# Two-layer hybrid of retention, compressed sparse attention and a gated recurrence

A Trainium2 kernel in Tile, and a series of changes to it. Each change is traced through the code, then its result is given.

For each of two layers the kernel projects 512 tokens with split float32r matmuls, runs a retention branch, an attention branch with compressed keys and a gated linear recurrence, and mixes their outputs through an output projection. No instruction is issued while the layer code runs: each engine call is recorded as an `Op`, with its dependencies found in `add` from overlapping rows and columns of buffers. `forward` then plans start times from `cost`, `lag` and the free slots of each tag, and `emit` issues the calls sorted by planned start. Every physical tile is allocated once under its own tag, and Tile derives the semaphores from the order in which the calls are emitted. TensorE accumulates into PSUM banks of the tags `A`, `M`, `S`, `T` and `O`, which ScalarE and VectorE read back.

## The inputs

The reference program's inputs, by name, type and shape:

~~~text
x: float32 [1, 512, 1024]
w_in: float32 [2, 1024, 3352]
w_out: float32 [2, 1024, 1024]
ln_g: float32 [2, 1024]
ln_b: float32 [2, 1024]
nsa_cmp_pos: float32 [2, 2, 32, 64]
nsa_cmp_w: float32 [2, 2, 2048, 64]
lru_conv_w: float32 [2, 4, 256]
lru_conv_b: float32 [2, 256]
lru_w_a: float32 [2, 4, 64, 64]
lru_b_a: float32 [2, 256]
lru_w_x: float32 [2, 4, 64, 64]
lru_b_x: float32 [2, 256]
lru_lambda: float32 [2, 256]
~~~

## The kernel

This version passes the check below. Parts that the changes do not touch are left out, as marked.

~~~python
import math
from contextlib import ExitStack
import numpy as np
import concourse.bass as bass
import concourse.tile as tile
from concourse import mybir
from concourse._compat import with_exitstack
F32 = mybir.dt.float32
F32R = mybir.dt.float32r
AF = mybir.ActivationFunctionType
ALU = mybir.AluOpType
AX = mybir.AxisListType
PSUM = bass.MemoryType.PSUM
P = 128
D = 1024
S = 512
DEPTH = 2
D_IN = 3352
KT = D // P
NT = S // P
RH = 4
HD = 64
NH = 8
N_CMP = 31
CMP_PAIRS = 16
CMP_L, CMP_ST = 32, 16
NEG = -1.0e30
LN_EPS = 1e-5
ALPHA = (2.0 * DEPTH) ** 0.25
TOKS = [1, 2, 0, 3]
_SPLIT = dict(rq=(0, 256), rk=(256, 512), rv=(512, 768), rg=(768, 1024), nq=(1024, 1536),
# ... lines 32 to 34 left out
def _cols(*names):
    out = []
    for n in names:
        lo, hi = _SPLIT[n]
        out.extend(range(lo, hi))
    return out
CHUNKS = [
# ... lines 42 to 55 left out
PERM = np.array([c for _, cols in CHUNKS for c in cols])
WOFF = {}
_o = 0
for _n, _c in CHUNKS:
    WOFF[_n] = (_o, len(_c))
    _o += len(_c)
C_MASK, C_MASKC, C_ANY, C_COS, C_SIN, C_DQ, C_DQ2, C_DV, C_ID, C_TRI = (
    0, 896, 1024, 1025, 1153, 1281, 1297, 1313, 1329, 1457)
C_N = 1585
# ... lines 65 to 83 left out
        c[:, C_DQ + 4 * i:C_DQ + 4 * i + 4] = 0.5 * e
        c[:, C_DQ2 + 4 * i:C_DQ2 + 4 * i + 4] = e * e
        c[:, C_DV + 4 * i:C_DV + 4 * i + 4] = (HD ** -0.5) / e
    c[:, C_ID:C_ID + P] = np.eye(P)
    c[:, C_TRI:C_TRI + P] = (p[:, None] <= f[None, :])
    return c.astype(np.float32)
LAG = dict(PE=dict(PE=0, DVE=196, ACT=197), DVE=dict(PE=202, DVE=127, ACT=128, POOL=155),
           ACT=dict(PE=281, DVE=152, ACT=148, POOL=170), POOL=dict(PE=203, DVE=60, ACT=75, POOL=100))
LAG_DMA = 2010.0
BEGIN = 600.0
ROUNDS = 6
COLD = 6827.0
TURN = 130.0
GRAIN = 8
DMA_RATE = 360.0
BANKS = dict(A=3, M=1, S=2, T=1, O=1)
PBUFS = 7
WARM = 9
NORM = [["AG", "AG", "VV", "VV"], ["AG", "AG", "VV", "VV"]]
LOCKS = True
K_ORDER = [0, 1, 6, 7, 2, 3, 4, 5]
W_HALVES = [0, 1]
WRAW = 2
WBUFS = 4
SCALE = "GGVV"
W_ENG = "GGGG"
SEED = 174
NOISE = 300.0
B_ATT = 50e3
B_LRU = 0.0
B_RET = 0.0
B_NG = 0.0
class Ref:
    def __init__(self, buf, chain=()):
        self.buf, self.chain = buf, chain
    def _then(self, name, *a, **k):
        return Ref(self.buf, self.chain + ((name, a, k),))
    def __getitem__(self, ix):
        return self._then("__getitem__", ix)
    def rearrange(self, *a, **k):
        return self._then("rearrange", *a, **k)
    def bitcast(self, *a):
        return self._then("bitcast", *a)
    def to_broadcast(self, *a):
        return self._then("to_broadcast", *a)
    def view(self, slot=None):
        ap = self.buf.pool.slots[self.buf.slot if slot is None else slot]
        for name, a, k in self.chain:
            ap = getattr(ap, name)(*a, **k)
        return ap
class Slots:
    def __init__(self, slots, tag):
        self.turns = tag in BANKS
        self.tag, self.slots, self.free, self.made, self.next = tag, slots, [], 0, 0
    def buf(self):
        self.made += 1
        return Ref(Buf(self, self.made - 1))
class Buf:
    def __init__(self, pool, at):
        self.pool, self.at, self.slot, self.users, self.left, self.last = pool, at, None, 0, 0, 0.0
        self.writes, self.reads, self.seen = [], [], {}
class Op:
    def __init__(self, eng, call, cost, table, lock, ix):
        self.eng, self.call, self.cost, self.table, self.lock, self.ix = eng, call, cost, table, lock, ix
        self.after, self.before, self.bufs = set(), [], set()
        self.start = self.end = 0.0
class Engine:
    def __init__(self, plan, name, queue):
        self.plan, self.name, self.queue = plan, name, queue
    def __getattr__(self, what):
        f = getattr(self.queue, what)
        def record(*args, **kw):
            refs = lambda xs: [x for x in xs if isinstance(x, Ref)]
            writes = refs(args[:1]) + refs([kw.get("accum_out")])
            reads = refs(args[1:]) + refs(v for k, v in kw.items() if k != "accum_out")
            def call():
                at = lambda x: x.view() if isinstance(x, Ref) else x
                return f(*[at(x) for x in args], **{k: at(v) for k, v in kw.items()})
            table = None
            if what == "activation":
                func = args[2]
                table = {AF.Sqrt: "sqrt", AF.Exp: "exp", AF.Tanh: "exp"}.get(func)
            self.plan.add(self.name, call, self.cost(what, args, kw), reads, writes, table, self.locks(what, args, kw))
        return record
    def locks(self, what, args, kw):
        at = lambda x: x.view(0) if isinstance(x, Ref) else x
        if self.name == "POOL":
            return True
        if self.name != "DVE":
            return False
        big = [at(x) for x in args[1:] if isinstance(x, Ref) and int(np.prod(at(x).shape[1:])) > 1]
        big += [at(v) for k, v in kw.items() if isinstance(v, Ref) and k not in ("accum_out", "scalar1", "scalar2")]
        sbuf = [x for x in big if x.space != PSUM]
        if len(sbuf) > 1:
            return True
        return what in ("tensor_copy", "tensor_scalar", "memset") and len(sbuf) == len(big) and at(args[0]).space != PSUM
    def together(self, *products):
        def call():
            for out, lhsT, rhs, kw in products:
                self.queue.matmul(out.view(), lhsT.view(), rhs.view(), **kw)
        cost = self.cost("matmul", products[0][:3], {}) + 102.0 * (len(products) - 1)
        self.plan.add(self.name, call, cost, [r for x in products for r in x[1:3]], [x[0] for x in products], None, False)
    def cost(self, what, args, kw):
        at = lambda x: x.view(0) if isinstance(x, Ref) else x
        size = lambda x: int(np.prod(x.shape[1:]))
        in_psum = lambda x: x.space == PSUM
        row = lambda x: x.offset // x.ap[0][0]
        out = at(args[0])
        n = size(out)
        if self.name == "SP":
            return max(475.0, out.nbytes() / DMA_RATE)
        if self.name == "PE":
            if what == "transpose":
                return 0.87 * at(args[1]).shape[0]
            m = size(at(args[1]))
            if at(args[2]).dtype == F32R:
                return max(0.4465 * n + 4.0, 0.86 * m)
            return max(1.8 * n, 1.73 * m)
        src = [at(x) for x in args[1:] if isinstance(x, Ref)]
        psum = any(in_psum(x) for x in src)
        moved = any(row(x) != row(out) for x in src)
        if self.name == "ACT":
            aps = any(isinstance(kw.get(k), Ref) for k in ("bias", "scale"))
            return (52 if psum else 93) + 0.833 * n + 93 * aps + 93 * ("accum_out" in kw) + 16 * moved
        n = max([n] + [size(x) for x in src])
        if self.name == "POOL":
            if kw.get("op") == ALU.pow:
                return 268 + 243.0 * n
            if what == "memset":
                return 60 + 0.5 * n
            return 230 + 0.863 * n if what == "tensor_scalar" else 120 + 2.2 * n
        if what == "reciprocal":
            return 60 + 6.3 * n
        if what == "tensor_tensor_scan":
            return 2.21 * n
        if what in ("tensor_copy", "tensor_scalar", "memset") and not psum and not in_psum(out):
            return 67 + 0.521 * n + 62 * (len(src) - 1) + 93 * moved
        return 70 + 1.042 * n + 93 * moved + (8 if what == "tensor_tensor_reduce" else 0)
class Plan:
    ENGINES = ("PE", "DVE", "ACT", "POOL", "SP")
    def __init__(self, nc):
        self.ops, self.cells, self.bias = [], {}, 0.0
        queues = (nc.tensor, nc.vector, nc.scalar, nc.gpsimd, nc.sync)
        self.engines = [Engine(self, e, q) for e, q in zip(self.ENGINES, queues)]
    def touched(self, ref):
        ap = ref.view(0)
        key = (tuple(map(tuple, ap.ap)), ap.offset, ap.space == PSUM)
        if key not in self.cells:
            (stride, count), *free = key[0]
            first, at = divmod(ap.offset, stride)
            cells = np.array([at])
            for st, n in free:
                cells = np.unique((cells[:, None] + st * np.arange(n)).ravel())
            if ap.space == PSUM:
                cells = np.arange(512)
                first, count = 0, P
            rows = sum(1 << q for q in range(first // 32, (first + count - 1) // 32 + 1))
            self.cells[key] = rows, sum(1 << int(c) for c in np.unique(cells // GRAIN))
        return self.cells[key]
    def add(self, eng, call, cost, reads, writes, table, lock):
        op = Op(eng, call, cost, table, lock and LOCKS, len(self.ops))
        for r in reads:
            q, m = self.touched(r)
            op.after.update(o for o, q2, m2 in r.buf.writes if q & q2 and m & m2)
        for r in writes:
            q, m = self.touched(r)
            op.after.update(o for o, q2, m2 in r.buf.writes + r.buf.reads if q & q2 and m & m2)
        for r in reads:
            r.buf.reads.append((op, *self.touched(r)))
        for r in writes:
            b, (q, m) = r.buf, self.touched(r)
# ... lines 255 to 260 left out
        for o in op.after:
            o.before.append(op)
        op.bias = self.bias
        self.ops.append(op)
    @staticmethod
    def release(op):
        return LAG_DMA if op.eng == "SP" else 200.0
    @staticmethod
    def lag(a, b):
        if a.eng == "SP":
            return LAG_DMA
        return LAG[a.eng].get(b.eng, 150.0)
# ... lines 273 to 285 left out
    def forward(self, prio):
# ... lines 287 to 289 left out
        for op in self.ops:
            op.wait, op.known = len(op.after), 0.0
        ready = {e: [] for e in self.ENGINES}
        free = dict.fromkeys(self.ENGINES, BEGIN)
# ... lines 294 to 298 left out
        def place(op):
            t = 0.0
            for b in op.bufs:
                if b.slot is None:
                    if b.pool.next != b.at or not b.pool.free:
                        return None
                    t = max(t, min(b.pool.free)[0])
                t = max([t] + [end + TURN for e, end in b.seen.items() if e != op.eng])
            return t
# ... lines 308 to 350 left out
    def backward(self):
# ... lines 352 to 368 left out
        ports = self.end
        ready = {e: [op for op in self.ops if op.eng == e and not wait[op]] for e in self.ENGINES}
        start = {}
        while len(start) < len(self.ops):
# ... lines 373 to 380 left out
            start[op] = free[op.eng] = best[0][0] - op.cost
            ports = start[op] if op.lock else ports
            ready[op.eng].remove(op)
            for b in op.bufs:
                if b.pool.turns and op.eng != "PE":
                    b.seen[op.eng] = start[op]
            for o, lag in pred[op]:
                known[o] = min(known[o], start[op] - lag)
                wait[o] -= 1
                if not wait[o]:
                    ready[o.eng].append(o)
        return start
    def emit(self):
        for op in sorted(self.order, key=lambda op: (op.start, op.ix)):
            op.call()
@with_exitstack
def hybrid_kernel(ctx: ExitStack, tc: tile.TileContext, xt_d, xn_d, w_in_d, w_out_d, gb_d, cmpw_d, cmpp_d, lruw_d,
# ... lines 398 to 400 left out
    T, V, A, G, Q = plan.engines
    pool = ctx.enter_context(tc.tile_pool(name="sb", bufs=1))
    dpool = ctx.enter_context(tc.tile_pool(name="dr", bufs=1, space=bass.MemoryType.DRAM))
    psum = ctx.enter_context(tc.tile_pool(name="ps", bufs=1, space=PSUM))
    kinds = {}
    def sb(shape, tag, bufs=1, dt=F32, where=pool):
        if tag not in kinds:
            names = [f"{tag}_{i}" for i in range(bufs)]
            kinds[tag] = Slots([where.tile(shape, dt, tag=n, name=n) for n in names], tag)
        return kinds[tag].buf()
    def bank(tag):
        return sb([P, 512], tag, BANKS[tag], where=psum)
    con = sb([P, C_N], "con")
    Q.dma_start(con, const_d)
    ident = con[:, C_ID:C_ID + P]
    mhalf = sb([P, 4], "mhalf")
    G.memset(mhalf, -0.5)
    kz = sb([P, 2, 2, P], "kz")
    z = [sb([P, 2, P], f"z{i}") for i in range(2)]
    V.memset(kz[:, 0, 0, :], 0.0)
    for t in z:
        G.memset(t, 0.0)
    zt = bank("T")
    for i in range(WARM):
        T.matmul(zt[:, :P], kz[:, 0, 0, :], kz[:, 0, 0, :], start=i == 0, stop=i == WARM - 1)
    V.memset(kz[:, 0, 1, :], 0.0)
    V.memset(kz[:, 1, :, :], 0.0)
    pc = sb([P, 4, P], "pc", 1, F32R)
    G.memset(pc.bitcast(F32)[2 * 32:], 0.0)
    XH = sb([P, KT, S], "XH", dt=F32R)
    XL = sb([P, KT, S], "XL", dt=F32R)
    BIG = 4 * S + 64 + 2 * CMP_PAIRS * HD
    def split(hi, lo, src, eng=None):
        A.activation(hi, src, AF.Copy)
        (eng or V).tensor_sub(lo, src, hi.bitcast(F32))
    chunks = []
    for l in range(DEPTH):
        for name, _ in CHUNKS:
            o, n = WOFF[name]
            chunks.append((l, name, w_in_d[l, :, KT * o:KT * (o + n)], n))
        for c in range(4):
            chunks.append((l, f"o{c}", w_out_d[l, :, KT * 256 * c:KT * 256 * (c + 1)], 256))
    parts = {}
    def weights(l, name):
        if (l, name) not in parts:
            cl, cname, src, n = chunks[len(parts)]
            assert (cl, cname) == (l, name), (l, name)
            s3 = src.rearrange("p (k n) -> p k n", k=KT)
            first = len(parts) == 0
            got = {}
            for h in W_HALVES:
                r = slice(4 * h, 4 * h + 4)
                raw = sb([P, 4, 280], "wr", WRAW)[:, :, :n]
                hi = sb([P, 4, 280], "wh", WBUFS, F32R)[:, :, :n]
                lo = sb([P, 4, 280], "wl", WBUFS, F32R)[:, :, :n]
                if first:
                    for k in range(4):
                        u = slice(k, k + 1)
                        Q.dma_start(raw[:, u, :], s3[:, r, :][:, u, :])
                        load_x(slice(4 * h + k, 4 * h + k + 1))
                        A.activation(hi[:, u], raw[:, u], AF.Copy)
                        (G if k % 2 else V).tensor_sub(lo[:, u], raw[:, u], hi.bitcast(F32)[:, u])
                else:
                    Q.dma_start(raw, s3[:, r, :])
                    for q in range(2):
                        u = slice(2 * q, 2 * q + 2)
                        A.activation(hi[:, u], raw[:, u], AF.Copy)
                        (G if W_ENG[2 * h + q] == "G" else V).tensor_sub(lo[:, u], raw[:, u], hi.bitcast(F32)[:, u])
                got[h] = (hi, lo)
            parts[(l, name)] = [(got[k // 4][0][:, k % 4, :], got[k // 4][1][:, k % 4, :]) for k in range(KT)]
        return parts[(l, name)]
    xstage = sb([P, BIG], "Y")[:, :KT * S].rearrange("p (k t) -> p k t", k=KT)
    def load_x(r):
        Q.dma_start(xstage[:, r, :], xt_d[r].rearrange("k p t -> p k t"))
        for k in range(r.start, r.stop):
            split(XH[:, k, :], XL[:, k, :], xstage[:, k, :])
    def proj_t(w, m, out):
        c = slice(m * P, (m + 1) * P)
        for n, k in enumerate(K_ORDER):
            hi, lo = w[k]
            T.matmul(out, hi[:, c], XH[:, k, :], start=(n == 0), stop=False)
            T.matmul(out, hi[:, c], XL[:, k, :], start=False, stop=False)
            T.matmul(out, lo[:, c], XH[:, k, :], start=False, stop=(n == KT - 1))
    def proj_n(w, tiles, order=K_ORDER):
        for n, k in enumerate(order):
            hi, lo = w[k]
            for i, out in tiles:
                t = slice(i * P, i * P + P)
                T.matmul(out, XH[:, k, t], hi, start=(n == 0), stop=False)
                T.matmul(out, XH[:, k, t], lo, start=False, stop=False)
                T.matmul(out, XL[:, k, t], hi, start=False, stop=(n == KT - 1))
    x_resid = xn_d
    for l in range(DEPTH):
# ... lines 494 to 527 left out
        V.tensor_scalar(ab, lam, -1.0, None, op0=ALU.mult)
        V.tensor_scalar(rl, ab, 0.0, None, op0=ALU.max)
        V.tensor_tensor(ab, ab, lam, op=ALU.max)
        A.activation(e_, ab, AF.Exp, scale=-1.0)
        V.tensor_scalar(s_, e_, 2.0, None, op0=ALU.add)
        V.reciprocal(s_, s_)
        V.tensor_tensor(s_, s_, e_, op=ALU.mult)
        V.tensor_tensor(s2, s_, s_, op=ALU.mult)
        V.tensor_scalar(acc, s2, 1.0 / 19, 1.0 / 17, op0=ALU.mult, op1=ALU.add)
        for q in (15, 13, 11, 9, 7, 5, 3, 1):
            V.tensor_tensor(acc, acc, s2, op=ALU.mult)
            V.tensor_scalar(acc, acc, 1.0 / q, None, op0=ALU.add)
        V.tensor_tensor(acc, acc, s_, op=ALU.mult)
        V.tensor_scalar(acc, acc, 2.0, None, op0=ALU.mult)
        V.tensor_tensor(acc, acc, rl, op=ALU.add)
        V.tensor_scalar(c1, acc, -4.0, None, op0=ALU.mult)
        V.tensor_scalar(c2, acc, 2.0, None, op0=ALU.mult)
        hb = sb([P, 2, 2], "hb")
        V.tensor_scalar(hb, lp[:, :, 5:7], 0.5, None, op0=ALU.mult)
        kst = sb([P, 2, 2, 2 * S + 32], "K", dt=F32R)
        kf = kst.bitcast(F32)
        w = weights(l, "nk")
        for b in range(2):
            ps = bank("A")
            proj_t(w, b, ps)
            for g in range(2):
                me = slice(HD * g, HD * g + HD)
                ot = slice(HD * (1 - g), HD * (1 - g) + HD)
                src = ps[me].rearrange("p (j t) -> p j t", j=NT)
                c = slice(S + 32, 2 * S + 32) if b else slice(0, S)
                def at(half, part, ap):
                    v = ap[half, g, part, c].rearrange("p (j t) -> p j t", j=NT)
                    return v if b else v[:, ::-1, :]
                A.activation(at(me, 0, kst), src, AF.Copy)
                V.tensor_sub(at(me, 1, kst), src, at(me, 0, kf))
                A.activation(kst[ot, g, 0, c], kf[me, g, 0, c], AF.Copy)
                V.tensor_copy(kst[ot, g, 1, c], kf[me, g, 1, c])
        qst = sb([P, NH, S], "Q", dt=F32R)
        qf = qst.bitcast(F32)
        def queries(half):
            w = weights(l, f"nq{half}")
            for m in range(2):
                ps = bank("A")
                proj_t(w, m, ps)
                h = 4 * half + 2 * m
                A.activation(qst[0:HD, h, :], ps[0:HD], AF.Copy)
                V.tensor_sub(qst[HD:, h, :], ps[0:HD], qf[0:HD, h, :])
                A.activation(qst[HD:, h + 1, :], ps[HD:], AF.Copy)
                V.tensor_sub(qst[0:HD, h + 1, :], ps[HD:], qf[HD:, h + 1, :])
        queries(0)
        vcs = sb([P, 2, 2 * HD], "vcs", dt=F32R)
        G.memset(vcs.bitcast(F32)[2 * 32:], 0.0)
        w = weights(l, "cmp")
        for i in range(2):
            ps = bank("A")
            proj_t(w, i, ps)
            for g in range(2):
                src = ps[HD * g:HD * g + HD]
                A.activation(kt2[i][0:HD, S * g:S * g + S], src, AF.Copy)
                V.tensor_copy(kt2[i][HD:, S * g:S * g + S - 1], kt2[i][0:HD, S * g + 1:S * g + S])
                G.memset(kt2[i][HD:, S * g + S - 1:S * g + S], 0.0)
        queries(1)
        pcs = [bank("M")[0:HD, :65], bank("T")[HD:, :65]]
        for m in range(CMP_PAIRS):
            T.together(*[(pcs[i], wc[i][:, m, :], kt2[i][:, 2 * m:2 * m + 64 * CMP_ST + 1:CMP_ST],
                          dict(start=(m == 0), stop=(m == CMP_PAIRS - 1))) for i in range(2)])
        for i in range(2):
            cs = sb([HD, 65], "cs", 2)
            A.activation(cs, pcs[i], AF.Copy)
            V.tensor_scalar(cs[:, :64], cs[:, :64], cs[:, 64:65], None, op0=ALU.add)
            if i == 0:
                c3 = cs[:, :64].rearrange("p (g n) -> p g n", g=2)
                A.activation(kst[:HD, :, 0, S:S + 32], c3, AF.Copy)
                V.tensor_sub(kst[:HD, :, 1, S:S + 32], c3, kf[:HD, :, 0, S:S + 32])
                for part in range(2):
                    V.tensor_copy(kst[HD:, :, part, S:S + 32], kf[:HD, :, part, S:S + 32])
            else:
                V.memset(cs[:, N_CMP:64:32], 0.0)
                pv = bank("M")
# ... lines 607 to 609 left out
                for r in range(2):
                    A.activation(vcs[32 * r:32 * r + 32, :, 0:HD], p3, AF.Copy)
                for r in range(2):
                    V.tensor_sub(vcs[32 * r:32 * r + 32, :, HD:], p3, vcs.bitcast(F32)[0:32, :, 0:HD])
        Y = sb([P, BIG], "Y")[:, :KT * S].rearrange("p (k t) -> p k t", k=KT)
        def ret_proj():
# ... lines 616 to 620 left out
            for half, nm in enumerate(("rq", "rk")):
                wr = weights(l, nm)
                for i in range(NT):
# ... lines 624 to 634 left out
                    G.tensor_tensor(r4[:, :, 0, :], t1[:, :, 0, :], t2[:, :, 0, :], op=ALU.subtract)
                    G.tensor_tensor(r4[:, :, 1, :], t1[:, :, 1, :], t2[:, :, 1, :], op=ALU.add)
            wr = weights(l, "rv")
            for i in range(NT):
# ... lines 639 to 650 left out
        def retention():
            for n in range(NT):
# ... lines 653 to 672 left out
                for h in range(RH):
                    T.matmul(py[:, h * HD:h * HD + HD], sm_[:, h, :], rv[n][:, h, :], start=(h == 0),
                             stop=(h == RH - 1 and n == 0))
                if n:
                    for a in range(2):
                        T.matmul(py[:, a * P:a * P + P], rqt[:, a, :], z[(n - 1) % 2][:, a, :], start=False, stop=(a == 1))
                if n < NT - 1:
                    pz = bank("M")
# ... lines 681 to 683 left out
                    for e in range(2):
                        hp, d = slice(HD * e, HD * e + HD), slice(HD * e, HD * e + HD)
                        z3 = pz[hp, :256].rearrange("p (a d) -> p a d", a=2)[:, :, d]
                        if n == 0:
                            V.tensor_copy(z[0][hp, :, d], z3)
                        else:
                            V.tensor_tensor(z[n % 2][hp, :, d], z3, z[(n - 1) % 2][hp, :, d], op=ALU.add)
                st = sb([P, 4, 6], "rst", 2)
                mv = sb([P, 4, 2], "rmv", 2)
                yn = sb([P, 4, HD], "ryn", 1)
                yf = yn.rearrange("p h d -> p (h d)")
                A.activation(yf, py[:, :256], AF.Copy)
                for h in range(RH):
                    V.bn_stats(st[:, h, :], yn[:, h, :])
# ... lines 698 to 700 left out
                V.tensor_tensor(rs, mv[:, :, 1], con[:, C_DQ2 + 4 * n:C_DQ2 + 4 * n + 4], op=ALU.mult)
                V.tensor_scalar(rs, rs, LN_EPS, None, op0=ALU.add)
                G.tensor_tensor(rs, rs, mhalf, op=ALU.pow)
                V.tensor_tensor(rs, rs, con[:, C_DQ + 4 * n:C_DQ + 4 * n + 4], op=ALU.mult)
                for h in range(RH):
                    V.tensor_scalar(yn[:, h, :], yn[:, h, :], mv[:, h, 0:1], rs[:, h:h + 1],
                                    op0=ALU.subtract, op1=ALU.mult)
                G.tensor_tensor(yf, yf, rgs[n], op=ALU.mult)
                yield
                pt = bank("M")
                for a in range(2):
                    T.transpose(pt[:, a * P:a * P + P], yf[:, a * P:a * P + P], ident)
                A.activation(Y[:, 0:2, n * P:n * P + P], pt[:, :256].rearrange("p (a t) -> p a t", a=2), AF.Copy)
                yield
        def lru():
            w = weights(l, "lx")
            v = []
            for c in range(2):
                ps = bank("A")
                proj_t(w, c, ps)
                lx = sb([P, S + 4], "R", 8)[:, :S + 3]
                G.memset(lx[:, 0:3], 0.0)
                A.activation(lx[:, 3:], ps, AF.Copy)
                xc = sb([P, S + 4], "R", 8)[:, :S]
                V.tensor_scalar(xc, lx[:, 0:S], lp[:, c, 0:1], lp[:, c, 4:5], op0=ALU.mult, op1=ALU.add)
                for k in range(1, 4):
                    V.scalar_tensor_tensor(xc, lx[:, k:k + S], lp[:, c, k:k + 1], xc, op0=ALU.mult, op1=ALU.add)
                v.append((xc, lx))
            ts = sb([P, 2, S], "lt")
            for c in range(2):
                xc, lx = v[c]
                a_ = sb([P, S + 4], "R", 8)[:, :S]
                t_ = ts[:, c, :]
                i_ = lx[:, 3:]
                for e in range(2):
                    me, ot = slice(HD * e, HD * e + HD), slice(HD * (1 - e), HD * (1 - e) + HD)
                    n = slice(P * (2 * c + e), P * (2 * c + e) + P)
                    xs = sb([P, S], "xs", 1, F32R)
                    A.activation(xs[me], xc[me], AF.Copy)
                    V.tensor_sub(xs[ot], xc[me], xs.bitcast(F32)[me])
                    pg = bank("M")
                    T.matmul(pg, lwh[:, n], xs, start=True, stop=False)
                    T.matmul(pg, lwl[:, n], xs, start=False, stop=True)
                    A.activation(t_[me], pg[me], AF.Tanh, scale=0.5, bias=hb[me, c, 0:1])
                    A.activation(i_[me], pg[ot], AF.Tanh, scale=0.5, bias=hb[me, c, 1:2])
                A.activation(a_, t_, AF.Exp, scale=c1[:, c:c + 1], bias=c1[:, c:c + 1])
                A.activation(t_, t_, AF.Tanh, scale=c2[:, c:c + 1], bias=c2[:, c:c + 1])
                V.scalar_tensor_tensor(i_, i_, 1.0, xc, op0=ALU.add, op1=ALU.mult)
                v[c] = (a_, t_, i_)
            A.activation(ts, ts, AF.Sqrt, scale=0.25)
            for c in range(2):
                a_, t_, i_ = v[c]
                V.scalar_tensor_tensor(t_, a_, 1.0, t_, op0=ALU.add, op1=ALU.mult)
                G.tensor_tensor(i_, i_, t_, op=ALU.mult)
                V.tensor_tensor_scan(Y[:, 6 + c, :], a_, i_, 0.0, op0=ALU.mult, op1=ALU.add)
            w = weights(l, "lg")
            for c in range(2):
                ps = bank("A")
                proj_t(w, c, ps)
                th = sb([P, S], "th", 2)
                A.activation(th, ps, AF.Tanh, scale=0.5)
                V.scalar_tensor_tensor(th, th, 1.0, ps, op0=ALU.add, op1=ALU.mult)
                V.scalar_tensor_tensor(Y[:, 6 + c, :], Y[:, 6 + c, :], 0.5, th, op0=ALU.mult, op1=ALU.mult)
        def gate_rec(d, i, g, b):
            V.reciprocal(d, d)
            gv = gate[:, i, 12 * g:12 * g + 12].rearrange("p (r b) -> p b r", b=3)[:, b, :]
            V.scalar_tensor_tensor(d, d, 0.25, gv, op0=ALU.mult, op1=ALU.mult)
        def scale_row(eng, p_, by):
            if eng == "A":
                A.activation(p_, p_, AF.Copy, scale=by)
            else:
                (G if eng == "G" else V).tensor_scalar(p_, p_, by, 1.0, op0=ALU.mult, op1=ALU.mult)
        def softmax(i, g, b, r, ps, p_, d, nmx):
            n = P * (i + 1)
            m = con[:, C_MASK + 384:C_MASK + 384 + n] if b == 0 else con[:, C_MASK + S - n:C_MASK + S]
            V.tensor_tensor_reduce(p_, ps, m, op0=ALU.add, op1=ALU.min, scale=-0.125, scalar=3.0e38,
                                   accum_out=nmx[:, r:r + 1])
            A.activation(p_, p_, AF.Exp, bias=nmx[:, r:r + 1], scale=-1.0, accum_out=d[:, r:r + 1])
        def softmax_cmp(i, g, pcm):
            pm = pcm[:, :, :N_CMP]
            mx = sb([P, 4], "mxc", 2)
            V.tensor_reduce(mx, pm, axis=AX.X, op=ALU.max)
            V.tensor_tensor(pm, pm, mx[:, :, None].to_broadcast([P, 4, N_CMP]), op=ALU.subtract)
            A.activation(pm, pm, AF.Exp, scale=0.125)
            d = sb([P, 4], "denc", 2)
            V.tensor_reduce(d, pm, axis=AX.X, op=ALU.add)
            gate_rec(d, i, g, 0)
            G.tensor_tensor(pm, pm, d[:, :, None].to_broadcast([P, 4, N_CMP]), op=ALU.mult)
        def scores(i, g, branches):
# ... lines 790 to 797 left out
            if pcm is not None:
                G.memset(pcm[:, :, N_CMP:], 0.0)
            if pcm is not None and i == NT - 1:
                sc = bank("S")
                s4 = sc[:, :2 * P].rearrange("p (r e n) -> p r e n", r=4, e=2)
                for r in range(4):
                    T.matmul(s4[:, r], qst[:, 4 * g + r, tok], kst[:, g, :, S:S + 32], start=True, stop=True)
                pm = pcm[:, :, :N_CMP]
                V.tensor_tensor(pm, s4[:, :, 1, :N_CMP], mk[:, None, :].to_broadcast([P, 4, N_CMP]), op=ALU.add)
                V.tensor_tensor(pm, pm, s4[:, :, 0, :N_CMP], op=ALU.add)
            for r in range(4):
                tile_ = sb([P, S], "P", PBUFS)
                if i == 0:
                    spans = [(S - n, S + 32 + n)]
                else:
                    spans = [(S + 32, S + 32 + n) if b else (S - n, S + (32 if i < NT - 1 else 0)) for b in branches]
                for lo, hi in spans:
                    pb = bank("S")
# ... lines 816 to 818 left out
                    if lo < S < hi:
                        V.tensor_tensor(pcm[:, r, :N_CMP], pb[:, S - lo:S - lo + N_CMP], mk, op=ALU.add)
                    for x, b in enumerate(branches):
                        if lo <= first[b] < hi:
                            p_ = tile_[:, x * n:x * n + n]
                            softmax(i, g, b, r, pb[:, first[b] - lo:first[b] - lo + n], p_, den[x], nmx[x])
                            probs[b].append(p_)
            for x, b in enumerate(branches):
                gate_rec(den[x], i, g, 1 + b)
# ... lines 828 to 830 left out
                softmax_cmp(i, g, pcm)
            return probs, pcm
        def values(i, g, probs, pcm, po, first, last):
            tok = slice(i * P, i * P + P)
            blocks = [(b, j) for b in probs for j in range(i + 1)]
            for b, j in blocks:
                pt = bank("T")
                c = (i - j) * P if b == 0 else j * P
                for r in range(4):
                    T.transpose(pt[:, r * P:r * P + P], probs[b][r][:, c:c + P], ident)
                th = sb([P, S], "pth", 2, F32R)
                tl = sb([P, S], "ptl", 2, F32R)
                split(th, tl, pt)
                T.matmul(po, vst[:, j, b, g, :], th, start=(first and (b, j) == blocks[0]), stop=False)
                T.matmul(po, vst[:, j, b, g, :], tl, start=False, stop=(last and pcm is None and (b, j) == blocks[-1]))
            if pcm is not None:
                pt = bank("T")
                T.transpose(pt[:, :P], pcm.rearrange("p r n -> p (r n)"), ident)
                for r in range(4):
                    A.activation(pc[0:32, r, :], pt[32 * r:32 * r + 32, :P], AF.Copy)
                for r in range(4):
                    V.tensor_sub(pc[32:64, r, :], pt[32 * r:32 * r + 32, :P], pc.bitcast(F32)[0:32, r, :])
                T.matmul(po, vcs[:, g, :], pc.rearrange("p r t -> p (r t)"), start=False, stop=last)
            if not last:
                return
            tmp = sb([HD, S], "otmp", 1)
            A.activation(tmp, po[HD:], AF.Copy)
            pv = po[:HD].rearrange("p (a e t) -> p a e t", a=2, e=2)
            tv = tmp.rearrange("p (a e t) -> p a e t", a=2, e=2)
            for e in range(2):
                V.tensor_tensor(Y[HD * e:HD * e + HD, 2 + 2 * g:4 + 2 * g, tok], pv[:, :, e, :], tv[:, :, e, :], op=ALU.add)
        plan.bias = B_ATT
        for i in TOKS:
            for g in range(2):
                po = bank("O")
                stages = [(1,), (0,)] if i > 1 else [(0, 1)]
                for n, branches in enumerate(stages):
                    probs, pcm = scores(i, g, branches)
                    values(i, g, probs, pcm, po, n == 0, n == len(stages) - 1)
        plan.bias = 0.0
        def out_gates():
            for half in range(2):
                w = weights(l, f"ng{half}")
                for m in range(2):
                    ps = bank("A")
                    proj_t(w, m, ps)
                    th = sb([P, S], "th", 2)
                    A.activation(th, ps, AF.Tanh, scale=0.5)
                    V.scalar_tensor_tensor(th, th, 1.0, ps, op0=ALU.add, op1=ALU.mult)
                    for i in TOKS:
                        t = slice(i * P, i * P + P)
                        yv = Y[:, 2 + 2 * half + m, t]
                        G.tensor_tensor(yv, yv, th[:, t], op=ALU.mult)
                    yield
        plan.bias = B_LRU
        lru()
        plan.bias = B_RET
        rot, rv, rgs = ret_proj()
        rc, og = retention(), out_gates()
        for n, _ in enumerate(rc):
            if n % 4 == 1:
                plan.bias = B_NG
                next(og)
                plan.bias = B_RET
        plan.bias = B_NG
        for _ in og:
            pass
        plan.bias = 0.0
        bst = sb([P, NT, 4, 6], "bst")
        xr = [None] * NT
# ... lines 901 to 908 left out
        def out_mm(c, i):
            ps = bank("A")
            dst = ps[:, :256]
            proj_n(weights(l, f"o{c}"), [(i, dst)])
            d = xr[i][c // 2][:, 256 * (c % 2):256 * (c % 2) + 256]
            V.scalar_tensor_tensor(d, d, ALPHA, dst, op0=ALU.mult, op1=ALU.add)
            V.bn_stats(bst[:, i, c, :], d)
# ... lines 916 to 982 left out
def kernel(**inputs):
# ... lines 984 to 988 left out
    for name, a in _layout(inputs).items():
        a = np.ascontiguousarray(a)
        arrays[f"in_{name}_dram"] = a
        args.append(nc.dram_tensor(f"in_{name}_dram", a.shape, mybir.dt.from_np(a.dtype), kind="ExternalInput").ap())
    args.append(nc.dram_tensor("out_0_dram", (S, D), F32, kind="ExternalOutput").ap())
# ... lines 994 to 999 left out
~~~

## The check

Each version is built for the chip and then run in the instruction-level simulator with its race detector on. The run must end, and the outputs must be finite and agree with the reference within bounds. A version can fail by a data race (a PSUM bank conflict among them), a semaphore race, a deadlock, NaN or inf, wrong values, a read of memory that it has not written, or a refusal by the build. The simulator fills memory that was never written with NaN and refuses most reads of bytes that still belong to an earlier tile. Tile gives a tile its slot at its first write; tiles of one tag take their slots in the order in which the code first writes them, while other ready work may be reordered; a deadlock over slots is found when the kernel is built.

## Change 1, to the kernel above

~~~diff
--- before.py
+++ after.py
@@ -99,6 +99,7 @@
 BANKS = dict(A=3, M=1, S=2, T=1, O=1)
 PBUFS = 7
 WARM = 9
+PCB = 1
 NORM = [["AG", "AG", "VV", "VV"], ["AG", "AG", "VV", "VV"]]
 LOCKS = True
 K_ORDER = [0, 1, 6, 7, 2, 3, 4, 5]
@@ -176,6 +177,8 @@
         sbuf = [x for x in big if x.space != PSUM]
         if len(sbuf) > 1:
             return True
+        if "accum_out" in kw:
+            return False
         return what in ("tensor_copy", "tensor_scalar", "memset") and len(sbuf) == len(big) and at(args[0]).space != PSUM
     def together(self, *products):
         def call():
@@ -192,6 +195,8 @@
         n = size(out)
         if self.name == "SP":
             return max(475.0, out.nbytes() / DMA_RATE)
+        if what == "dma_start":
+            return 475.0
         if self.name == "PE":
             if what == "transpose":
                 return 0.87 * at(args[1]).shape[0]
@@ -204,21 +209,20 @@
         moved = any(row(x) != row(out) for x in src)
         if self.name == "ACT":
             aps = any(isinstance(kw.get(k), Ref) for k in ("bias", "scale"))
-            return (52 if psum else 93) + 0.833 * n + 93 * aps + 93 * ("accum_out" in kw) + 16 * moved
+            some = psum and src[0].shape[0] < P
+            return (52 if psum else 93) + 0.833 * n + 93 * aps + 93 * ("accum_out" in kw) + 16 * moved + 110 * some
         n = max([n] + [size(x) for x in src])
         if self.name == "POOL":
             if kw.get("op") == ALU.pow:
-                return 268 + 243.0 * n
+                return 164.0 * n
             if what == "memset":
                 return 60 + 0.5 * n
-            return 230 + 0.863 * n if what == "tensor_scalar" else 120 + 2.2 * n
+            return 230 + 0.863 * n if what == "tensor_scalar" else 58 + 2.28 * n
         if what == "reciprocal":
             return 60 + 6.3 * n
-        if what == "tensor_tensor_scan":
-            return 2.21 * n
         if what in ("tensor_copy", "tensor_scalar", "memset") and not psum and not in_psum(out):
-            return 67 + 0.521 * n + 62 * (len(src) - 1) + 93 * moved
-        return 70 + 1.042 * n + 93 * moved + (8 if what == "tensor_tensor_reduce" else 0)
+            return 67 + 0.521 * n + 62 * (len(src) - 1)
+        return 70 + 1.042 * n + 62 * (what == "scalar_tensor_tensor" and len(src) > 2) + (8 if what == "tensor_tensor_reduce" else 0)
 class Plan:
     ENGINES = ("PE", "DVE", "ACT", "POOL", "SP")
     def __init__(self, nc):
@@ -425,8 +429,6 @@
         T.matmul(zt[:, :P], kz[:, 0, 0, :], kz[:, 0, 0, :], start=i == 0, stop=i == WARM - 1)
     V.memset(kz[:, 0, 1, :], 0.0)
     V.memset(kz[:, 1, :, :], 0.0)
-    pc = sb([P, 4, P], "pc", 1, F32R)
-    G.memset(pc.bitcast(F32)[2 * 32:], 0.0)
     XH = sb([P, KT, S], "XH", dt=F32R)
     XL = sb([P, KT, S], "XL", dt=F32R)
     BIG = 4 * S + 64 + 2 * CMP_PAIRS * HD
@@ -576,7 +578,6 @@
                 V.tensor_sub(qst[0:HD, h + 1, :], ps[HD:], qf[HD:, h + 1, :])
         queries(0)
         vcs = sb([P, 2, 2 * HD], "vcs", dt=F32R)
-        G.memset(vcs.bitcast(F32)[2 * 32:], 0.0)
         w = weights(l, "cmp")
         for i in range(2):
             ps = bank("A")
@@ -846,11 +847,12 @@
             if pcm is not None:
                 pt = bank("T")
                 T.transpose(pt[:, :P], pcm.rearrange("p r n -> p (r n)"), ident)
+                pc = sb([P, 4, P], "pc", PCB, F32R)
                 for r in range(4):
                     A.activation(pc[0:32, r, :], pt[32 * r:32 * r + 32, :P], AF.Copy)
                 for r in range(4):
                     V.tensor_sub(pc[32:64, r, :], pt[32 * r:32 * r + 32, :P], pc.bitcast(F32)[0:32, r, :])
-                T.matmul(po, vcs[:, g, :], pc.rearrange("p r t -> p (r t)"), start=False, stop=last)
+                T.matmul(po, vcs[0:64, g, :], pc[0:64].rearrange("p r t -> p (r t)"), start=False, stop=last)
             if not last:
                 return
             tmp = sb([HD, S], "otmp", 1)
~~~

The change revises `locks` and `cost`, requests `pc` per use in `values`, drops the `pc` and `vcs` memsets, and limits the compressed-branch matmul to 64 rows. Two things are to be checked: whether `vcs[0:64]` and `pc[0:64]` are fully written before that matmul reads them, and whether the order planned from the new costs respects every dependency and gives every buffer a slot.

The loops over `r in range(2)` write `vcs[32 * r:32 * r + 32, :, 0:HD]` on ACT and the `HD:` half on DVE: rows 0 to 63, both `g`, all 128 columns. Four `A.activation` calls fill rows 0 to 31 of `pc` and four `V.tensor_sub` calls rows 32 to 63, each 128 of 512 columns. The matmul reads exactly `vcs[0:64, g, :]` and `pc[0:64]`, and `add` puts the overlapping writes into its `op.after`. The dropped rows were zero in both operands, so the sum is unchanged.

`op.after` contains no cost and no lock. All costs stay positive; a DVE memset, without inputs, gets 5 + 0.521 * n. `emit` sorts on `(op.start, op.ix)`, so a tie keeps recording order, and Tile's waits follow that order.

`place` serves a tag in request order, so a later Buf never takes an earlier one's slot. The earliest unplaced op has all its predecessors placed. Each `pc` ends with its matmul, at most one per `values` call, and `vcs` is requested once per layer, so single slots suffice under any costs.

Verdict: it passes the check.

Result: the version passed the check.

## Change 2, to the kernel above

~~~diff
--- before.py
+++ after.py
@@ -194,31 +194,28 @@
             return max(475.0, out.nbytes() / DMA_RATE)
         if self.name == "PE":
             if what == "transpose":
-                return 0.87 * at(args[1]).shape[0]
+                return 0.86 * at(args[1]).shape[0]
             m = size(at(args[1]))
             if at(args[2]).dtype == F32R:
-                return max(0.4465 * n + 4.0, 0.86 * m)
-            return max(1.8 * n, 1.73 * m)
+                return max(0.4219 * n, 0.835 * m)
+            return 1.676 * max(n, m)
         src = [at(x) for x in args[1:] if isinstance(x, Ref)]
         psum = any(in_psum(x) for x in src)
-        moved = any(row(x) != row(out) for x in src)
         if self.name == "ACT":
             aps = any(isinstance(kw.get(k), Ref) for k in ("bias", "scale"))
-            return (52 if psum else 93) + 0.833 * n + 93 * aps + 93 * ("accum_out" in kw) + 16 * moved
+            return (52 if psum else 93) + 0.833 * n + 93 * aps + 93 * ("accum_out" in kw)
         n = max([n] + [size(x) for x in src])
         if self.name == "POOL":
             if kw.get("op") == ALU.pow:
-                return 268 + 243.0 * n
+                return 164.0 * n
             if what == "memset":
                 return 60 + 0.5 * n
-            return 230 + 0.863 * n if what == "tensor_scalar" else 120 + 2.2 * n
+            return 230 + 0.863 * n if what == "tensor_scalar" else 58 + 2.28 * n
         if what == "reciprocal":
             return 60 + 6.3 * n
-        if what == "tensor_tensor_scan":
-            return 2.21 * n
         if what in ("tensor_copy", "tensor_scalar", "memset") and not psum and not in_psum(out):
-            return 67 + 0.521 * n + 62 * (len(src) - 1) + 93 * moved
-        return 70 + 1.042 * n + 93 * moved + (8 if what == "tensor_tensor_reduce" else 0)
+            return 67 + 0.521 * n + 62 * (len(src) - 1)
+        return 70 + 1.042 * n + 62 * (what == "scalar_tensor_tensor" and len(src) > 2) + (8 if what == "tensor_tensor_reduce" else 0)
 class Plan:
     ENGINES = ("PE", "DVE", "ACT", "POOL", "SP")
     def __init__(self, nc):
~~~

The change replaces cost estimates for PE, ACT, POOL and DVE instructions in `Engine.cost`, removing `moved` and the `tensor_tensor_scan` case. Two things are to be checked: whether every name that the remaining branches of `cost` read is still defined, and whether the order that `forward` and `emit` derive from the new costs keeps all dependencies and finds a slot for every buffer.

After the edit the branches of `cost` read `at`, `size`, `in_psum`, `out`, `n`, `m`, `src`, `psum` and `aps`, each assigned above its use. `moved` was read in the ACT return and in the last two DVE returns, and all three lost the term; `row` stays as an unused lambda. A `tensor_tensor_scan` over 512 columns falls to the last line, 70 + 1.042 * 512. A DVE memset has an empty `src` and gets 5 + 0.521 * n. Every path returns a positive number.

`add` builds `op.after` from `touched` and the Buf lists, with no cost in it. `forward` begins each op with `op.wait` equal to `len(op.after)`, and `emit` breaks equal starts by `op.ix`. Tile takes its waits from the emitted order.

`place` refuses a Buf unless `b.pool.next` equals `b.at`, so slots go out in request order. If the earliest unplaced op still needs a slot, only earlier Bufs of that tag can hold one, and the recorded calls fit: four `P` tiles per `scores` call against `PBUFS = 7`, one `po` at a time, at most eight `R` buffers against 8. No cost can close a circle.

Verdict: it passes the check.

Result: the version passed the check.

## Change 3, on top of change 2

~~~diff
--- before.py
+++ after.py
@@ -99,6 +99,7 @@
 BANKS = dict(A=3, M=1, S=2, T=1, O=1)
 PBUFS = 7
 WARM = 9
+PCB = 1
 NORM = [["AG", "AG", "VV", "VV"], ["AG", "AG", "VV", "VV"]]
 LOCKS = True
 K_ORDER = [0, 1, 6, 7, 2, 3, 4, 5]
@@ -187,7 +188,6 @@
         at = lambda x: x.view(0) if isinstance(x, Ref) else x
         size = lambda x: int(np.prod(x.shape[1:]))
         in_psum = lambda x: x.space == PSUM
-        row = lambda x: x.offset // x.ap[0][0]
         out = at(args[0])
         n = size(out)
         if self.name == "SP":
@@ -422,8 +422,6 @@
         T.matmul(zt[:, :P], kz[:, 0, 0, :], kz[:, 0, 0, :], start=i == 0, stop=i == WARM - 1)
     V.memset(kz[:, 0, 1, :], 0.0)
     V.memset(kz[:, 1, :, :], 0.0)
-    pc = sb([P, 4, P], "pc", 1, F32R)
-    G.memset(pc.bitcast(F32)[2 * 32:], 0.0)
     XH = sb([P, KT, S], "XH", dt=F32R)
     XL = sb([P, KT, S], "XL", dt=F32R)
     BIG = 4 * S + 64 + 2 * CMP_PAIRS * HD
@@ -573,7 +571,6 @@
                 V.tensor_sub(qst[0:HD, h + 1, :], ps[HD:], qf[HD:, h + 1, :])
         queries(0)
         vcs = sb([P, 2, 2 * HD], "vcs", dt=F32R)
-        G.memset(vcs.bitcast(F32)[2 * 32:], 0.0)
         w = weights(l, "cmp")
         for i in range(2):
             ps = bank("A")
@@ -581,7 +578,7 @@
             for g in range(2):
                 src = ps[HD * g:HD * g + HD]
                 A.activation(kt2[i][0:HD, S * g:S * g + S], src, AF.Copy)
-                V.tensor_copy(kt2[i][HD:, S * g:S * g + S - 1], kt2[i][0:HD, S * g + 1:S * g + S])
+                V.tensor_copy(kt2[i][HD:, S * g:S * g + S - 1], src[:, 1:])
                 G.memset(kt2[i][HD:, S * g + S - 1:S * g + S], 0.0)
         queries(1)
         pcs = [bank("M")[0:HD, :65], bank("T")[HD:, :65]]
@@ -715,20 +712,17 @@
             for c in range(2):
                 ps = bank("A")
                 proj_t(w, c, ps)
-                lx = sb([P, S + 4], "R", 8)[:, :S + 3]
-                G.memset(lx[:, 0:3], 0.0)
-                A.activation(lx[:, 3:], ps, AF.Copy)
                 xc = sb([P, S + 4], "R", 8)[:, :S]
-                V.tensor_scalar(xc, lx[:, 0:S], lp[:, c, 0:1], lp[:, c, 4:5], op0=ALU.mult, op1=ALU.add)
-                for k in range(1, 4):
-                    V.scalar_tensor_tensor(xc, lx[:, k:k + S], lp[:, c, k:k + 1], xc, op0=ALU.mult, op1=ALU.add)
-                v.append((xc, lx))
+                A.activation(xc, ps, AF.Identity, scale=lp[:, c, 3:4], bias=lp[:, c, 4:5])
+                for k in range(2, -1, -1):
+                    V.scalar_tensor_tensor(xc[:, 3 - k:], ps[:, :S - 3 + k], lp[:, c, k:k + 1], xc[:, 3 - k:],
+                                           op0=ALU.mult, op1=ALU.add)
+                v.append((xc, sb([P, S + 4], "R", 8)[:, :S]))
             ts = sb([P, 2, S], "lt")
             for c in range(2):
-                xc, lx = v[c]
+                xc, i_ = v[c]
                 a_ = sb([P, S + 4], "R", 8)[:, :S]
                 t_ = ts[:, c, :]
-                i_ = lx[:, 3:]
                 for e in range(2):
                     me, ot = slice(HD * e, HD * e + HD), slice(HD * (1 - e), HD * (1 - e) + HD)
                     n = slice(P * (2 * c + e), P * (2 * c + e) + P)
@@ -843,11 +837,12 @@
             if pcm is not None:
                 pt = bank("T")
                 T.transpose(pt[:, :P], pcm.rearrange("p r n -> p (r n)"), ident)
+                pc = sb([P, 4, P], "pc", PCB, F32R)
                 for r in range(4):
                     A.activation(pc[0:32, r, :], pt[32 * r:32 * r + 32, :P], AF.Copy)
                 for r in range(4):
                     V.tensor_sub(pc[32:64, r, :], pt[32 * r:32 * r + 32, :P], pc.bitcast(F32)[0:32, r, :])
-                T.matmul(po, vcs[:, g, :], pc.rearrange("p r t -> p (r t)"), start=False, stop=last)
+                T.matmul(po, vcs[0:64, g, :], pc[0:64].rearrange("p r t -> p (r t)"), start=False, stop=last)
             if not last:
                 return
             tmp = sb([HD, S], "otmp", 1)
~~~

The change computes the `lru` convolution directly from `ps`, fills `kt2` from PSUM, requests `pc` per use, and drops two memsets for a 64-row matmul. Two things are to be checked: whether the shifted slices and `lp` columns give the same causal four-tap sum, and whether the `R` buffers can be placed in request order although `i_` is first written after the convolutions.

The old taps read `lx[:, k:k + S]` with three zero columns ahead of `ps`, so tap k takes `ps[t + k - 3]`. The new activation writes all 512 columns as `lp[:, c, 3:4]` times `ps[t]` plus `lp[:, c, 4:5]`. For k = 2, 1, 0 the DVE adds `ps[:, :S - 3 + k]` into `xc[:, 3 - k:]`; both spans are 511, 510 and 509 columns, so column t gains `ps[t - (3 - k)]`. These are the same four taps. Each call has one PSUM tensor input, the limit in the Trainium skill (PSUM — Partial Sum Buffer).

The `R` requests run xc0, i0, xc1, i1, a0, a1: six of 8 slots. `place` holds xc1 until i0 is placed, and a0 until i1. The first write of i0 needs `xs` and `pg`, fed by xc0 and no further `A` bank. That of i1 needs xc1, plus `xs` and bank `M`, freed without a0. Both waits end.

The `kt2` copy takes columns 1 to 511 of `src`, the same values. Rows 0 to 63 of `vcs` and `pc` are written whole before their matmul.

Verdict: it passes the check.

Result: the version passed the check.

## Change 4, on top of change 2

~~~diff
--- before.py
+++ after.py
@@ -99,6 +99,7 @@
 BANKS = dict(A=3, M=1, S=2, T=1, O=1)
 PBUFS = 7
 WARM = 9
+PCB = 1
 NORM = [["AG", "AG", "VV", "VV"], ["AG", "AG", "VV", "VV"]]
 LOCKS = True
 K_ORDER = [0, 1, 6, 7, 2, 3, 4, 5]
@@ -187,7 +188,6 @@
         at = lambda x: x.view(0) if isinstance(x, Ref) else x
         size = lambda x: int(np.prod(x.shape[1:]))
         in_psum = lambda x: x.space == PSUM
-        row = lambda x: x.offset // x.ap[0][0]
         out = at(args[0])
         n = size(out)
         if self.name == "SP":
@@ -422,8 +422,6 @@
         T.matmul(zt[:, :P], kz[:, 0, 0, :], kz[:, 0, 0, :], start=i == 0, stop=i == WARM - 1)
     V.memset(kz[:, 0, 1, :], 0.0)
     V.memset(kz[:, 1, :, :], 0.0)
-    pc = sb([P, 4, P], "pc", 1, F32R)
-    G.memset(pc.bitcast(F32)[2 * 32:], 0.0)
     XH = sb([P, KT, S], "XH", dt=F32R)
     XL = sb([P, KT, S], "XL", dt=F32R)
     BIG = 4 * S + 64 + 2 * CMP_PAIRS * HD
@@ -573,7 +571,6 @@
                 V.tensor_sub(qst[0:HD, h + 1, :], ps[HD:], qf[HD:, h + 1, :])
         queries(0)
         vcs = sb([P, 2, 2 * HD], "vcs", dt=F32R)
-        G.memset(vcs.bitcast(F32)[2 * 32:], 0.0)
         w = weights(l, "cmp")
         for i in range(2):
             ps = bank("A")
@@ -843,11 +840,12 @@
             if pcm is not None:
                 pt = bank("T")
                 T.transpose(pt[:, :P], pcm.rearrange("p r n -> p (r n)"), ident)
+                pc = sb([P, 4, P], "pc", PCB, F32R)
                 for r in range(4):
                     A.activation(pc[0:32, r, :], pt[32 * r:32 * r + 32, :P], AF.Copy)
                 for r in range(4):
                     V.tensor_sub(pc[32:64, r, :], pt[32 * r:32 * r + 32, :P], pc.bitcast(F32)[0:32, r, :])
-                T.matmul(po, vcs[:, g, :], pc.rearrange("p r t -> p (r t)"), start=False, stop=last)
+                T.matmul(po, vcs[0:64, g, :], pc[0:64].rearrange("p r t -> p (r t)"), start=False, stop=last)
             if not last:
                 return
             tmp = sb([HD, S], "otmp", 1)
~~~

The change requests `pc` inside `values`, removes the memsets of the upper rows of `pc` and `vcs`, restricts their matmul to rows 0 to 63, and deletes the helper `row`. Two things are to be checked: whether `vcs[0:64]` and `pc[0:64]` are fully written before the matmul reads them, and whether each reuse of the single `pc` slot waits for the previous matmul's read.

`vcs` gets two ACT copies at `vcs[32 * r:32 * r + 32, :, 0:HD]` and two DVE subtractions into the `HD:` columns, for r = 0 and 1. That is rows 0 to 63, both `g`, columns 0 to 127. `pc` gets four ACT copies into rows 0 to 31 and four DVE subtractions into rows 32 to 63, each 128 columns of 512. The matmul reads `vcs[0:64, g, :]` and `pc[0:64]`, all among those cells, and `add` puts every overlapping write into its `op.after`. Rows 64 to 127 were zero in both operands, so leaving them out keeps the sum.

With `PCB = 1` all requests of the tag resolve to one tile. Each Buf is used by nine ops, and the matmul is the last because it depends on the other eight. The next Buf needs `b.pool.next` equal to `b.at` and an entry in `b.pool.free`, and `place` starts it no earlier than that entry's time. Its first ACT copy is emitted after the matmul, and Tile makes this write to the same tile wait for the read. `row` has no reader left in `cost`.

Verdict: it passes the check.

Result: the version passed the check.

## Change 5, on top of change 4

~~~diff
--- before.py
+++ after.py
@@ -845,7 +845,7 @@
                     A.activation(pc[0:32, r, :], pt[32 * r:32 * r + 32, :P], AF.Copy)
                 for r in range(4):
                     V.tensor_sub(pc[32:64, r, :], pt[32 * r:32 * r + 32, :P], pc.bitcast(F32)[0:32, r, :])
-                T.matmul(po, vcs[0:64, g, :], pc[0:64].rearrange("p r t -> p (r t)"), start=False, stop=last)
+                T.matmul(po, vcs[:, g, :], pc.rearrange("p r t -> p (r t)"), start=False, stop=last)
             if not last:
                 return
             tmp = sb([HD, S], "otmp", 1)
~~~

The change widens the compressed-branch matmul in `values` from rows 0 to 63 of `vcs` and `pc` to all 128 rows. Two things are to be checked: whether rows 64 to 127 of both `vcs` and `pc` have been written before the matmul reads them, and whether the products of those rows add exactly zero to `po`.

In the version this change starts from, the writes to `vcs` are the two loops over `r in range(2)`: rows 0 to 31 and 32 to 63, columns `0:HD` from ACT and `HD:` from DVE. The memset of the upper rows is gone. `pc` is requested in `values` and receives rows 0 to 31 from `A.activation` and rows 32 to 63 from `V.tensor_sub`; its upper memset is gone as well. The matmul now names `vcs[:, g, :]` and the whole of `pc`, 128 rows each, so 64 rows of either operand were never written.

Neither upper half holds zeros. Their products are unwritten times unwritten, and with the simulator's fill that is NaN; on a chip it is whatever the bytes hold, added to all 512 columns of `po`.

Both operands are faulty, and `vcs` is met first. It is the `lhsT`, and the Trainium skill (TensorE: Matmul & The Clock Gate) puts loading the stationary operand ahead of streaming the moving one. The first compressed-branch matmul of layer 0 therefore fails on its read of `vcs`.

Verdict: it reads memory that it has not written, or goes out of bounds.

Result: the version read memory that it had not written, or went out of bounds.

~~~text
RuntimeError: Attempt to read data for sbuf tensor vcs_0_113 (id: 48) accessed memory that's partially uninitialized
~~~
